# A change to a kernel

A Trainium2 kernel in raw Bass. Each change is traced through the code before it is run; then its result is given, and at the end why.

## The inputs

From the reference program:

~~~python
D_MODEL = 1024
BATCH = 1
SEQ = 256
DEPTH = 2
N_META = 16
D_CONV = 512
CONV_A_WIDTH = 3
DN_HEADS = 4
DN_HEAD_DIM = 128
DN_DIM = DN_HEADS * DN_HEAD_DIM
DN_CONV_WIDTH = 4
DN_CHUNK = 64
D_MIX = D_CONV + DN_DIM
IN_DIM = 3 * D_CONV + 4 * DN_DIM + 2 * DN_HEADS
SWA_HEADS = 16
SWA_KV_HEADS = 4
SWA_HEAD_DIM = 64
SWA_WINDOW = 128
SWA_BLOCK = 128
D_FF = 2816
FFN_CONV_WIDTH = 3
EPS = 1e-6
N_EVEN = (DEPTH + 1) // 2
N_ODD = DEPTH // 2
N_HEADS = 16
HEAD_DIM = D_MODEL // N_HEADS
D_FF_2 = 4 * D_MODEL
N_MIXERS = 2
N_A_LAYERS = (DEPTH + 1) // 2
N_B_LAYERS = DEPTH // 2
NUM_BUCKETS = 32
MAX_DISTANCE = 128
MOBA_BLOCK = 256
MOBA_TOPK = 3
MOBA_Q_CHUNK = 64
DSA_Q_LORA = 256
DSA_KV_LORA = 256
IDX_HEADS = 8
IDX_DIM = 64
DSA_TOPK_MAX = 256
DSA_Q_CHUNK = 128
DSA_IN_DIM = DSA_Q_LORA + DSA_KV_LORA + IDX_DIM + IDX_HEADS
NEG = -1e30
_drawn_inputs = setup_inputs
def setup_inputs(seed=0):
    out = dict(first_inputs(seed))
    for name, value in second_inputs(seed + 1).items():
        if name != "x":
            out[name + "_2"] = value
    return out
def setup_inputs(seed=0):
    import zlib
    import numpy as np
    out = dict(_drawn_inputs(seed))
    spreads = {}
    factors = {'swa_q_norm_w': 5.555,
     'swa_k_norm_w': 5.458,
     'swa_sinks': 8.0,
     'dsa_g_q_2': 3.002,
     'dsa_g_kv_2': 4.969}
    for name, (base, spread) in spreads.items():
        noise = np.random.default_rng([zlib.crc32(name.encode()), seed]).standard_normal(out[name].shape)
        drawn = base * np.exp(spread * noise) if base else spread * noise
        out[name] = __import__('jax').numpy.asarray(drawn.astype(out[name].dtype))
    for name, factor in factors.items():
        out[name] = (out[name] * factor).astype(out[name].dtype)
    return out
~~~

## The kernel

This version passes the check below. Parts that the changes do not touch are left out, as marked.

~~~python
from contextlib import ExitStack
import numpy as np
import concourse.bass as bass
from concourse import mybir
F32 = mybir.dt.float32
F32R = mybir.dt.float32r
ALU = mybir.AluOpType
ACT = mybir.ActivationFunctionType
AX_X = mybir.AxisListType.X
P = 128
D = 1024
KD = D // P
META = 16
SEQ = 256
T = META + SEQ
# ... lines 16 to 18 left out
EPS = 1e-6
NEG = -1e30
GONE = -3e38
TOPK = 64
HEADS = 16
HD = 64
BUCKETS = 32
CH = ((0, META), (META, P), (META + P, P))
# ... lines 27 to 38 left out
RING = 4
BANKS = 4
AHEAD = 3
# ... lines 42 to 62 left out
        self.piece0, self.tile0 = piece0, tile0
# ... lines 64 to 72 left out
LIN, NPIECES = plan()
WIDTHS = [lin.width for lin in LIN.values() for _ in range(lin.pieces)]
IN_UP = 3
def build(nc, x_t, weights, params_d, consts_d, rel_scratch, out_t):
    ctx = ExitStack()
    with ctx:
        sems = {}
        def S(name):
            if name not in sems:
                sems[name] = ctx.enter_context(nc.semaphore(name))
            return sems[name]
# ... lines 84 to 104 left out
        y_hi = sb("y_hi", [P, KD, T], F32R)
        y_lo = sb("y_lo", [P, KD, T], F32R)
# ... lines 107 to 112 left out
        eps = sb("eps", [P, 1])
        gb = sb("gb", [P, 2, IN_UP + T])
        cb = sb("cb", [P, 2, T])
        sg = sb("sg", [P, 2, T])
        vr = sb("vr", [P, 2, T])
        av = sb("av", [P, 2, T])
        small = sb("small", [P, 64])
# ... lines 120 to 135 left out
        def C(name, n=P):
            a, w = CONST_AT[name]
            return cst[0:n, a:a + w]
        def prm_col(name, j=0, n=P):
            a = PARAM_AT[name][0] + j
            return prm[0:n, a:a + 1] if isinstance(a, int) else prm[0:n, bass.ds(a, 1)]
        bank = [ctx.enter_context(nc.psum_tensor(f"bank{i}", [P, 512], F32)) for i in range(8)]
        ident = C("ident")
# ... lines 144 to 148 left out
        evac_done = S("evac_done")
        x_hi_ready, x_lo_ready = S("x_hi_ready"), S("x_lo_ready")
        y_hi_ready, y_lo_ready = S("y_hi_ready"), S("y_lo_ready")
# ... lines 152 to 161 left out
        Y0 = {"mix_out": 0, "swa_out": 8, "moba_out": 16, "dsa_q": 24, "dsa_out": 28}
# ... lines 163 to 196 left out
        def act_round(act, g, i=0, step=RING):
            if g >= END_PIECE:
                return
            slot, turn = at_piece(g, i, step)
            act.wait_ge(landed[slot], 16 * (g // RING + 1) + i * (16 * step // RING))
            if g >= RING:
                act.wait_ge(piece_used, g - RING + 1 + i * step)
            nc.scalar.activation(w_hi[:, slot, 0:WIDTHS[g]], raw[:, slot, 0:WIDTHS[g]],
                                 ACT.Copy).then_inc(hi_ready, 1)
        def dve_rest(dve, g, i=0, step=RING):
            if g >= END_PIECE:
                return
            slot, _ = at_piece(g, i, step)
            dve.wait_ge(hi_ready, g + 1 + i * step)
            nc.vector.tensor_tensor(w_lo[:, slot, 0:WIDTHS[g]], raw[:, slot, 0:WIDTHS[g]],
                                    w_hi[:, slot, 0:WIDTHS[g]].bitcast(F32),
                                    ALU.subtract).then_inc(lo_ready, 1)
        def wait_tile(eng, lin, t, i=0, step=0):
# ... lines 215 to 226 left out
        def pe_tile(pe, lin, t, i=0, step=0, ready=None, part=None):
            a, n = cols(lin.name, t)
            out = tile_bank(lin, t)[:, 0:n]
            part = part or (0, lin.chunks)
            if part[0] == 0 and lin.tile0 + t >= BANKS:
                behind = 2 if lin in (LIN["swa_in"], LIN["moba_in"]) else BANKS
                pe.wait_ge(evac_done, lin.tile0 + t - behind + 1 + i * step)
            for q in range(lin.per_tile):
                g = lin.piece0 + t // lin.per_piece * lin.per_tile + q
                slot = g % RING
                pe.wait_ge(lo_ready, g + 1 + i * (step * lin.per_tile // lin.per_piece))
                k = lin.chunks // lin.per_tile
                for c in range(max(0, part[0] - q * k), min(k, part[1] - q * k)):
                    w0 = (t % lin.per_piece * k + c) * P
                    whi, wlo = w_hi[:, slot, w0:w0 + P], w_lo[:, slot, w0:w0 + P]
                    chunk = q * k + c
                    if ready is not None:
                        ready(chunk)
                    xh, xl = inputs(lin.name, chunk, t)
                    end = chunk == lin.chunks - 1
                    nc.tensor.matmul(out, whi, xh, start=(chunk == 0), stop=False)
                    nc.tensor.matmul(out, whi, xl, start=False, stop=False)
                    mm = nc.tensor.matmul(out, wlo, xh, start=False, stop=end)
                if t % lin.per_piece == lin.per_piece - 1 and part[0] < (q + 1) * k <= part[1]:
                    mm.then_inc(piece_used, 1)
                elif lin.per_piece > 1 and t % lin.per_piece < lin.per_piece - 1:
                    mm.then_inc(S("part_done"), 1)
        def norm_sum(pe, name):
# ... lines 255 to 257 left out
            nc.tensor.matmul(bank[4][:, 0:n], C("ones"), acc[:, a:a + n], start=True,
                             stop=True).then_inc(ms_done, 1)
        def pe_linear(pe, name, tiles=None):
            lin = LIN[name]
            tiles = tiles or lin.tiles
            def ready(c):
                if name in NORMS:
                    pe.wait_ge(x_lo_ready, 8 * NORMS[name] + c + 1)
                elif name in A0:
                    pe.wait_ge(a_lo_ready, A0[name] + c + 1)
                elif name == "dsa_k":
# ... lines 269 to 275 stand in the diff
            for t in range(begun, min(4, tiles)):
                pe_tile(pe, lin, t, ready=ready if t == 0 else None)
                if name == "mix_in" and t == 2:
                    pe.wait_ge(S("ones_loaded"), 16)
                    norm_sum(pe, name)
                if name == "mix_in" and t == 3:
                    pe.wait_ge(loaded, 16)
                    nc.tensor.matmul(bank[7][0:HEADS, 0:VLEN],
                                     prm[0:BUCKETS, PARAM_AT["rel"][0]:PARAM_AT["rel"][0] + HEADS],
                                     C("onehot", BUCKETS), start=True, stop=True).then_inc(S("rel_done"), 1)
# ... lines 286 to 288 left out
            if lin.per_piece == 1 and rounds > 0:
                with pe.Fori(0, rounds) as i:
                    for t in range(4):
                        pe_tile(pe, lin, 4 + t, i, 4)
# ... lines 293 to 295 left out
            for t in rest:
                pe_tile(pe, lin, t)
        def act_std(act, name):
# ... lines 299 to 301 left out
            nc.scalar.activation(std[:, 0:n], bank[4][:, 0:n], ACT.Sqrt, bias=eps[:, 0:1],
                                 scale=1.0 / D).then_inc(std_done, 1)
        def dve_rstd(dve, name):
# ... lines 305 to 307 left out
            nc.vector.reciprocal(rstd[:, 0:n], std[:, 0:n]).then_inc(rstd_done, 1)
# ... lines 309 to 312 left out
        def act_x_hi(act, name, c):
            nc.scalar.activation(x_hi[:, c, :], h[:, c, :], ACT.Copy,
                                 scale=norm_w(name, c)).then_inc(x_hi_ready, 1)
        def dve_x_lo(dve, name, c):
            dve.wait_ge(x_hi_ready, 8 * NORMS[name] + c + 1)
            nc.vector.scalar_tensor_tensor(out=x_lo[:, c, :], in0=h[:, c, :], scalar=norm_w(name, c),
                                           in1=x_hi[:, c, :].bitcast(F32), op0=ALU.mult,
                                           op1=ALU.subtract).then_inc(x_lo_ready, 1)
        pool_count = [0]
        def pool_link(pool, ins):
            pool_count[0] += 1
            ins.then_inc(pool_own, 1)
            pool.wait_ge(pool_own, pool_count[0])
        def pool_squares(pool, c):
            if c == 0:
                ins = nc.gpsimd.tensor_tensor(acc[:], h[:, c, :], h[:, c, :], ALU.mult)
            else:
                pool_link(pool, nc.gpsimd.tensor_tensor(sq[:], h[:, c, :], h[:, c, :], ALU.mult))
                ins = nc.gpsimd.tensor_tensor(acc[:], acc[:], sq[:], ALU.add)
            if c == KD - 1:
                ins.then_inc(acc_done, 1)
# ... lines 334 to 336 left out
        def dve_link(dve, ins):
            dve_count[0] += 1
            ins.then_inc(dve_own, 1)
            dve.wait_ge(dve_own, dve_count[0])
        def act_link(act, ins):
            act_count[0] += 1
            ins.then_inc(act_own, 1)
            act.wait_ge(act_own, act_count[0])
        def dve_resid(dve, name):
# ... lines 346 to 348 left out
            for t in range(lin.tiles):
# ... lines 350 to 354 left out
                nc.vector.tensor_tensor(h[:, t, a:a + n], tile_bank(lin, t)[:, 0:n], h[:, t, a:a + n],
                                        ALU.add).then_inc(evac_done, 1)
# ... lines 357 to 364 left out
        def act_resid(act, name):
            lin = LIN[name]
            for t in range(lin.tiles):
# ... lines 368 to 370 left out
                act.wait_ge(evac_done, lin.tile0 + t + 1)
# ... lines 372 to 393 left out
        def dve_gated(dve, name):
# ... lines 395 to 403 left out
            def low(j, i):
                dve.wait_ge(a_hi_ready, a0 + j + 1 + 2 * i)
                nc.vector.tensor_tensor(a_lo[:, j + 2 * i, c0:], av[:, j % 2, c0:],
                                        a_hi[:, j + 2 * i, c0:].bitcast(F32),
                                        ALU.subtract).then_inc(a_lo_ready, 1)
            def slot_a(j, i):
# ... lines 410 to 416 left out
                nc.vector.tensor_tensor(gb[:, j % 2, IN_UP + g0:], tile_bank(lin, 2 * j)[:, 0:n], rstd[:, g0:],
                                        ALU.mult).then_inc(evac_done, 1)
            def slot_b(j, i):
# ... lines 420 to 422 left out
                nc.vector.scalar_tensor_tensor(out=cb[:, j % 2, c0:], in0=g[:, IN_UP - 1 + c0:IN_UP - 1 + T],
                                               scalar=conv_w(name, 1, j + 2 * i), in1=cb[:, j % 2, c0:],
                                               op0=ALU.mult, op1=ALU.add).then_inc(S("tap2_done"), 1)
                wait_tile(dve, lin, 2 * j + 1, i, 4)
                nc.vector.tensor_tensor(vr[:, j % 2, c0:], tile_bank(lin, 2 * j + 1)[:, 0:T - c0], rstd[:, c0:],
                                        ALU.mult).then_inc(evac_done, 1)
                dve.wait_ge(S("tap2_done"), p0 + j + 1 + 2 * i)
                nc.vector.scalar_tensor_tensor(out=cb[:, j % 2, c0:], in0=g[:, IN_UP - 2 + c0:IN_UP - 2 + T],
                                               scalar=conv_w(name, 0, j + 2 * i), in1=cb[:, j % 2, c0:],
                                               op0=ALU.mult, op1=ALU.add).then_inc(S("conv_done"), 1)
# ... lines 433 to 437 left out
        def act_gated(act, name):
# ... lines 439 to 442 left out
            def high(j, i):
                act.wait_ge(a_ready, p0 + j + 1 + 2 * i)
                nc.scalar.activation(a_hi[:, j + 2 * i, c0:], av[:, j % 2, c0:],
                                     ACT.Copy).then_inc(a_hi_ready, 1)
# ... lines 447 to 452 left out
            def slot_b(j, i):
                act_round(act, lin.piece0 + 2 * j + 1 + AHEAD, i, 4)
                act.wait_ge(evac_done, lin.tile0 + 2 * j + 1 + 4 * i)
                nc.scalar.activation(cb[:, j % 2, c0:], gb[:, j % 2, IN_UP + c0:], ACT.Copy,
                                     scale=conv_w(name, 2, j + 2 * i)).then_inc(S("tap_done"), 1)
# ... lines 458 to 477 left out
        oT = place(where[y_hi.name] + 4 * T, "oT", [P, 4, T])[0]
        pb, _ = place(u_at + 12 * T + 3 * 4 * T, "pb", [P, 2, 512])
        state, _ = place(squares_at + 3 * 3 * 512, "state", [P, 2, 4, P])
        xm, _ = place(u_at + 8 * T, "xm", [P, 2, 512])
        xt, _ = place(u_at + 12 * T + 2 * 4 * T, "xt", [P, 2, 512])
        rr, at = place(where[y_lo.name] + 4 * T, "rr", [P, 512])
        vn, _ = place(at, "vn", [P, 512])
# ... lines 485 to 497 left out
                    slot(t, i)
        def dn_w(tap, f):
            return prm_col("dn_conv", tap * QKV + f)
        INV_BANKS = {1: (bank[0][:, :], bank[5][:, :], bank[6][:, :]),
                     2: (bank[1][:, :], bank[7][:, :], bank[2][:, :]),
                     0: tuple(bank[4][:, 4 * META * i:4 * META * (i + 1)] for i in range(3))}
        BC = (bank[0], bank[1], bank[2], bank[7])
        ROWS = [(x, n) for x in (8, 4) for n in range(3)]
# ... lines 506 to 511 stand in the diff
        p_ready = [S(f"p_ready{n}") for n in range(3)]
        y_done = [S(f"y_done{n}") for n in range(3)]
        xt_ready = [S(f"xt_ready{n}") for n in range(3)]
        def by_head(ap):
            return ap.rearrange("p (h c) -> p h c", h=4)
        def yt_bank(n):
            return INV_BANKS[n][2][:, 0:4 * CH[n][1]]
        def half(ap, level, odd):
            return ap.rearrange("p (g x b) -> p g x b", x=2, b=1 << (level - 1))[:, :, odd, :]
        def odd_of(n, level):
            c = CH[n][1]
# ... lines 523 to 528 left out
        def dve_mix(dve, name):
            lin = LIN[name]
            def conv(t, i, *between):
                g = gb[:, t % 2, :]
                dve.wait_ge(S("mix_tap3"), t + 1 + 4 * i)
                taps = ((2, S("mix_tap2")), (1, S("mix_tap1")), (0, S("mix_conv")))
                for (tap, done), other in zip(taps, between):
                    nc.vector.scalar_tensor_tensor(
                        out=cb[:, t % 2, :], in0=g[:, tap:tap + T], scalar=dn_w(tap, t + 4 * i),
                        in1=cb[:, t % 2, :], op0=ALU.mult, op1=ALU.add).then_inc(done, 1)
# ... lines 539 to 541 left out
            def slot(t, i):
                def read_out():
                    wait_tile(dve, lin, t, i, 4)
                    nc.vector.tensor_tensor(gb[:, t % 2, IN_UP:], tile_bank(lin, t)[:, 0:T], rstd[:],
                                            ALU.mult).then_inc(evac_done, 1)
# ... lines 547 to 554 left out
            def plain(t, dst, n=P):
                wait_tile(dve, lin, t)
                nc.vector.tensor_tensor(dst, tile_bank(lin, t)[0:n, 0:T], rstd[0:n, :],
                                        ALU.mult).then_inc(evac_done, 1)
            def side(k):
                t = SIDE0 + k
                j, part = (k - 4) // 3, (k - 4) % 3
                if k < 4:
                    plain(t, zs[:, k, :])
                else:
                    plain(t, (vr[:, 0, :], vr[:, 1, :], sg[:, 0, :])[part])
                dve_rest(dve, lin.piece0 + t + AHEAD)
                if k < 4:
                    return
                if part == 1 and j:
                    y_low(dve, "mix_out", j - 1, av[:, (j - 1) % 2, :])
                if part == 2:
                    dve.wait_ge(S("glu_tap"), j + 1)
                    g = gb[:, j % 2, :]
                    for tap in (1, 0):
                        dve_link(dve, nc.vector.scalar_tensor_tensor(
                            out=cb[:, j % 2, :], in0=g[:, 1 + tap:1 + tap + T],
                            scalar=prm_col("conv_a", tap * 4 + j), in1=cb[:, j % 2, :],
                            op0=ALU.mult, op1=ALU.add))
                    dve.wait_ge(evac_done, lin.tile0 + t + 1)
                    nc.vector.tensor_tensor(av[:, j % 2, :], cb[:, j % 2, :], sg[:, 0, :],
                                            ALU.mult).then_inc(S("y_ready"), 1)
                if k == SIDES - 1:
                    y_low(dve, "mix_out", 3, av[:, 1, :])
            mix_slots(dve, slot)
            dve.wait_ge(S("rel_done"), 1)
            nc.vector.tensor_tensor(relv[:], bank[7][0:HEADS, 0:VLEN], C("future", HEADS),
                                    ALU.add).then_inc(S("rel_ready"), 1)
# ... lines 588 to 598 left out
            for t0, c in CH:
                nc.vector.tensor_tensor_scan(ba[0:4, t0:t0 + c], C("ones", 4)[:, 0:1].to_broadcast([4, c]),
                                             g3[0:4, t0:t0 + c], 0.0, ALU.mult,
                                             ALU.add).then_inc(S("rows_ready"), 1)
            dve_link(dve, nc.vector.tensor_scalar(g1[32:36, :], g1[32:36, :], 1.0, None, ALU.add))
            nc.vector.reciprocal(ba[32:36, :], g1[32:36, :]).then_inc(S("rows_ready"), 1)
# ... lines 605 to 613 left out
            nc.vector.reciprocal(l2r[0:8, :], l2s[:]).then_inc(S("l2_ready"), 1)
# ... lines 615 to 624 left out
            for n, (t0, c) in enumerate(CH):
                for hd in range(4):
                    ins = nc.vector.tensor_scalar(dm[0:c, n, hd * c:(hd + 1) * c], decb[0:c, hd, t0:t0 + c],
                                                  colsb[0:c, n, hd:hd + 1], 0.0, ALU.subtract, ALU.min)
                ins.then_inc(S("diff_ready"), 1)
                nc.vector.tensor_copy(dlast[:, n, :], decb[:, :, t0 + c - 1]).then_inc(S("dlast_ready"), 1)
            dve.wait_ge(S("dlast_ready"), 3)
            nc.vector.tensor_tensor(kdc[:], dlast[:], colsb[:, :, 0:4], ALU.subtract).then_inc(
# ... lines 633 to 637 left out
            for n, (t0, c) in enumerate(CH):
# ... lines 639 to 648 left out
                dve_link(dve, nc.vector.tensor_tensor(qk_t[0:c, n, 0:w], bank[5 + n][0:c, 0:w],
                                                      dm[0:c, n, 0:w], ALU.mult))
                q3 = qk_t[0:c, n, 0:w].rearrange("p (h c) -> p h c", h=4)
                nc.vector.tensor_tensor(q3, q3, C("incl", c)[:, 0:c].unsqueeze(1).to_broadcast([c, 4, c]),
                                        ALU.mult).then_inc(S("qk_t_ready"), 1)
            side(7)
            for level, n in INVERSE:
                t0, c = CH[n]
                w = 4 * c
                if n == 1 and 2 <= level <= 6:
                    side(7 + level)
                if level == 1:
                    dve.wait_ge(bt_ready[n], 1)
                    nc.vector.tensor_tensor(by_head(xt_of(n)[0:c, 0:w]),
                                            ident[0:c, 0:c].unsqueeze(1).to_broadcast([c, 4, c]),
                                            by_head(bt[0:c, n, 0:w]), ALU.subtract).then_inc(xt_ready[n], 1)
                    if n == 0:
                        side(8)
                    continue
                dve.wait_ge(y_done[n], level - 1)
                if level < LEVELS[n]:
                    x = half(xm_of(n)[0:c, 0:w], level, 0)
                    nc.vector.tensor_tensor(x, x, half(INV_BANKS[n][1][0:c, 0:w], level, 0),
                                            ALU.subtract).then_inc(S("x_ready"), 1)
# ... lines 673 to 718 stand in the diff
                                    ALU.subtract).then_inc(y_lo_ready, 1)
        def act_mix(act, name):
            lin = LIN[name]
            def silu(t, i):
                act.wait_ge(S("mix_conv"), t + 1 + 4 * i)
                nc.scalar.activation(qkv[:, t + 4 * i, :], cb[:, t % 2, :],
                                     ACT.Silu).then_inc(S("mix_silu"), 1)
            def slot(t, i):
                act_round(act, lin.piece0 + t + AHEAD, i, 4)
# ... lines 728 to 733 left out
            def tap3(t, i):
                act.wait_ge(evac_done, lin.tile0 + t + 1 + 4 * i)
                if t > 1:
                    act.wait_ge(S("mix_silu"), t - 1 + 4 * i)
                nc.scalar.activation(cb[:, t % 2, :], gb[:, t % 2, IN_UP:], ACT.Copy,
                                     scale=dn_w(3, t + 4 * i)).then_inc(S("mix_tap3"), 1)
            def side(k):
                t = SIDE0 + k
                j, part = (k - 4) // 3, (k - 4) % 3
                act_round(act, lin.piece0 + t + AHEAD)
                if k < 4:
                    act.wait_ge(evac_done, lin.tile0 + t + 1)
                    nc.scalar.activation(zs[:, k, :], zs[:, k, :], ACT.Silu).then_inc(S("z_ready"), 1)
                elif part == 0 and j:
                    y_high(act, "mix_out", j - 1, av[:, (j - 1) % 2, :], j)
                elif part == 2:
                    act.wait_ge(S("glu_ready"), j + 1)
                    nc.scalar.activation(cb[:, j % 2, :], gb[:, j % 2, IN_UP:], ACT.Copy,
                                         scale=prm_col("conv_a", 8 + j)).then_inc(S("glu_tap"), 1)
                if k == SIDES - 1:
                    y_high(act, "mix_out", 3, av[:, 1, :], 4)
# ... lines 755 to 761 left out
            act.wait_ge(evac_done, lin.tile0 + BA + 1)
            act_link(act, nc.scalar.activation(g1[0:4, :], braw[0:4, :], ACT.Abs,
                                               bias=prm_col("dt_bias", 0, 4)))
# ... lines 765 to 767 left out
            nc.scalar.activation(g2[0:4, :], g1[0:4, :], ACT.Ln, bias=1.0).then_inc(S("gates_act"), 1)
# ... lines 769 to 771 left out
            nc.scalar.activation(l2s[:], bank[5][0:8, 0:T], ACT.Sqrt, bias=eps[0:8, 0:1],
                                 scale=1.0).then_inc(S("l2_std"), 1)
            side(4)
            for hd in range(4):
                act.wait_ge(S("bc_done"), hd + 1)
                nc.scalar.activation(decb[:, hd, :], BC[hd][:, 0:T], ACT.Copy).then_inc(
                    S("decb_ready"), 1)
                nc.scalar.activation(expb[:, hd, :], BC[hd][:, 0:T], ACT.Exp).then_inc(
# ... lines 780 to 784 left out
            nc.scalar.activation(glast[:], dlast[:], ACT.Exp).then_inc(S("exps_ready"), 1)
# ... lines 786 to 791 left out
            side(6)
            for i, (x, n) in enumerate(ROWS):
                c = CH[n][1]
                if i == 3:
                    act.wait_ge(S("qk_t_ready"), 3)
                    side(7)
                act.wait_ge(S("rows_done"), i + 1)
                for hd in range(4):
                    hs = slice(hd * P, (hd + 1) * P)
                    ins = nc.scalar.activation(
                        (bv if x == 8 else kd)[0:c, n, hs], bank[4 - 4 * (i % 2)][0:c, hs], ACT.Copy,
                        scale=colsb[0:c, n, 32 + hd:33 + hd] if x == 8 else kdc[0:c, n, hd:hd + 1])
                ins.then_inc(S("rows_read"), 1)
            for level, n in INVERSE:
                t0, c = CH[n]
                w = 4 * c
                act.wait_ge(p_done[n], level)
                if level == 1:
                    nc.scalar.activation(xm_of(n)[0:c, 0:w], INV_BANKS[n][0][0:c, 0:w],
                                         ACT.Copy).then_inc(p_ready[n], 1)
                else:
                    act.wait_ge(S("cleared"), 4)
                    nc.scalar.activation(half(p_of(n)[0:c, 0:w], level, 0), half(INV_BANKS[n][0][0:c, 0:w], level, 0),
# ... lines 815 to 834 stand in the diff
            act.wait_ge(S("y_ready"), count)
            nc.scalar.activation(y_hi[:, c, a:a + n], y, ACT.Copy).then_inc(y_hi_ready, 1)
        def pool_mix(pool, name):
            nc.gpsimd.memset(ba[:], 0.0).then_inc(S("cleared"), 1)
            nc.gpsimd.memset(colsb[:], 0.0).then_inc(S("cleared"), 1)
            nc.gpsimd.memset(l2r[:], 0.0).then_inc(S("cleared"), 1)
            for f in range(8):
                pool.wait_ge(S("mix_silu"), f + 1)
                nc.gpsimd.tensor_tensor(sqb[:, f, :], qkv[:, f, :], qkv[:, f, :],
                                        ALU.mult).then_inc(S("sqk_ready"), 1)
            def glu(j):
                pool.wait_ge(evac_done, LIN[name].tile0 + A0_TILE + 3 * j + 2)
                nc.gpsimd.tensor_tensor(gb[:, j % 2, IN_UP:], vr[:, 0, :], vr[:, 1, :],
                                        ALU.mult).then_inc(S("glu_ready"), 1)
# ... lines 849 to 851 left out
            nc.gpsimd.tensor_tensor(expb[:], qkv[:, 0:4, :], expb[:], ALU.mult).then_inc(S("qd_ready"), 1)
            for level, n in INVERSE:
                t0, c = CH[n]
# ... lines 855 to 861 left out
                m = C("levels", c)[:, (level - 1) * P:(level - 1) * P + c]
                nc.gpsimd.tensor_tensor(by_head(bt[0:c, n, 0:w]), by_head(a_t[0:c, n, 0:w]),
                                        m.unsqueeze(1).to_broadcast([c, 4, c]),
                                        ALU.mult).then_inc(bt_ready[n], 1)
                if (level, n) == (1, 0):
                    nc.gpsimd.memset(pb0[:], 0.0)
                    nc.gpsimd.memset(pb[:], 0.0).then_inc(S("cleared"), 1)
                    pool.wait_ge(S("cleared"), 4)
                if level >= 3 and n == (0 if level <= LEVELS[0] else 2):
                    for m in (1, 2, 0):
                        if level <= LEVELS[m]:
                            pool.wait_ge(y_done[m], level - 2)
# ... lines 874 to 881 stand in the diff
            pe_linear(pe, name, SIDE0)
            def side(k):
                if k >= 4:
                    pe.wait_ge(evac_done, lin.tile0 + SIDE0 + k)
                pe_tile(pe, lin, SIDE0 + k)
            for k in range(4):
                side(k)
            for f in range(8):
                pe.wait_ge(S("sqk_ready"), f + 1)
                mm = nc.tensor.matmul(bank[5][0:8, 0:T], C("head128")[:, 7 - f:15 - f], sqb[:, f, :],
                                      start=(f == 0), stop=(f == 7))
            mm.then_inc(S("l2_sum"), 1)
            side(4)
            pe.wait_ge(S("rows_ready"), 4)
            for n, (t0, c) in enumerate(CH):
                tr = nc.tensor.transpose(bank[6][0:c, n * 36:(n + 1) * 36], ba[0:36, t0:t0 + c],
                                         ident[0:36, 0:36])
            tr.then_inc(S("cols_ps"), 1)
            for b in range(16):
                if b == 8:
                    side(5)
# ... lines 903 to 923 left out
            for i, (x, n) in enumerate(ROWS):
                t0, c = CH[n]
# ... lines 926 to 934 left out
            for level in range(1, 8):
                for n in (1, 2, 0):
                    if level > LEVELS[n]:
                        continue
                    t0, c = CH[n]
                    pbank = INV_BANKS[n][0]
                    if level == 1:
                        pe.wait_ge(xt_ready[n], 1)
                        for hd in range(4):
                            hs = slice(hd * c, (hd + 1) * c)
                            mm = nc.tensor.transpose(pbank[0:c, hs], xt_of(n)[0:c, hs], ident[0:c, 0:c])
                    else:
# ... lines 947 to 951 left out
                        for hd in range(4):
                            hs = slice(hd * c, (hd + 1) * c)
                            mm = nc.tensor.matmul(half(pbank[0:c, hs], level, 0), bt[0:c, n, hs],
                                                  half(xm_of(n)[0:c, hs], level, 0), start=True, stop=True)
                    mm.then_inc(p_done[n], 1)
                if level <= 5:
                    side(8 + level)
                for n in (1, 2, 0):
                    if level == 1 or level > LEVELS[n]:
                        continue
                    t0, c = CH[n]
                    pe.wait_ge(p_ready[n], level)
                    if level >= 3:
                        pe.wait_ge(S("odd_zero"), INVERSE.index((level, n)) - 5)
                    p = p_of(n)
                    for hd in range(4):
                        hs = slice(hd * c, (hd + 1) * c)
                        if level < LEVELS[n]:
                            nc.tensor.matmul(half(INV_BANKS[n][1][0:c, hs], level, 0), xt_of(n)[0:c, hs],
                                             half(p[0:c, hs], level, 0), start=True, stop=True)
# ... lines 972 to 977 stand in the diff
                    for hd in range(4):
# ... lines 979 to 984 stand in the diff
                    hs = slice(hd * P, (hd + 1) * P)
# ... lines 986 to 991 stand in the diff
                        pe.wait_ge(p_ready[0], LEVELS[0])
                    for hd in range(4):
                        hs = slice(hd * P, (hd + 1) * P)
                        mm = nc.tensor.matmul(bank[4][:, hs], kd[0:c, n, hs], vn[0:c, hs],
# ... lines 996 to 1024 stand in the diff
                self.slots, self.score_banks, self.outs, self.masked = slots, score_banks, outs, masked
                self.name, self.y, self.wa, self.wb = name, y, wa, wb
                self.first, self.extra = first, extra
                self.c0 = wa + extra
                self.q, self.k, self.v = q, k, v
                self.bias_a, self.bias_b, self.scale = bias_a, bias_b, scale
                self.sm, self.pt, self.st = tiles
# ... lines 1032 to 1072 left out
        def pair_values(pe, at, p, extra=None):
            at.wait(pe, "pt", 2 * p + 2)
            if p >= len(at.outs):
                pe.wait_ge(y_lo_ready, Y0[at.y] + p - len(at.outs) + 1)
# ... lines 1077 to 1085 left out
        def pair_reduce(dve, at, p):
            for j in range(2):
# ... lines 1088 to 1095 left out
                for (x, c0, w), src, bias in zip(at.parts(), (0, at.wa), (at.bias_a(u), at.bias_b(u))):
                    nc.vector.tensor_tensor_reduce(
                        out=at.slot(u)[:, c0:c0 + w], in0=at.score_bank(u)[:, src:src + w], in1=bias,
                        scale=at.scale(u, x), scalar=GONE, op0=ALU.add, op1=ALU.max,
# ... lines 1100 to 1104 left out
        def pair_norm(dve, at, p):
            for j in range(2):
                u = 2 * p + j
                at.wait(dve, "exp", 2 * u + 2)
                nc.vector.reciprocal(at.st[:, u, 6:8], at.st[:, u, 4:6]).then_inc(at.s["rec"], 1)
# ... lines 1110 to 1120 left out
        def pair_low(dve, at, p):
            dve.wait_ge(y_hi_ready, Y0[at.y] + p + 1)
            nc.vector.tensor_tensor(y_lo[:, p, META:T], at.out(p)[:, 0:SEQ],
                                    y_hi[:, p, META:T].bitcast(F32), ALU.subtract).then_inc(y_lo_ready, 1)
# ... lines 1125 to 1159 left out
        SWA_EARLY = 6
# ... lines 1161 to 1243 left out
        def act_swa(act, name):
            lin = LIN[name]
            def squares_mean(t):
                act.wait_ge(S("rq_sum"), t + 1)
                nc.scalar.activation(msm[:, 2 * t:2 * t + 2], bank[7][0:META, 64 + 2 * t:66 + 2 * t], ACT.Copy,
                                     bias=EPS, scale=1.0 / HD).then_inc(S("ms_ready"), 1)
                nc.scalar.activation(msv[:, 4 * t:4 * t + 4], bank[7][:, 4 * t:4 * t + 4], ACT.Copy, bias=EPS,
                                     scale=1.0 / HD).then_inc(S("ms_ready"), 1)
# ... lines 1252 to 1256 left out
            nc.scalar.activation(ks4[:], bank[5][0:4, 0:T], ACT.Sqrt, bias=eps[0:4, 0:1],
                                 scale=1.0 / HD).then_inc(S("swa_act"), 1)
# ... lines 1259 to 1327 left out
        def pe_swa(pe, name):
# ... lines 1329 to 1382 left out
            def early(c):
                pe.wait_ge(y_lo_ready, Y0["swa_out"] + c + 1)
# ... lines 1385 to 1425 left out
        MOBA_EARLY = 7
# ... lines 1427 to 1497 left out
        def pe_moba(pe, name):
# ... lines 1499 to 1508 left out
            def early(c):
                pe.wait_ge(y_lo_ready, Y0["moba_out"] + c + 1)
# ... lines 1511 to 1677 left out
        def act_dsa(act, name):
            lin, q, k, v = LIN[name], LIN["dsa_q"], LIN["dsa_k"], LIN["dsa_v"]
            def deviations(g):
                act.wait_ge(S("c_sum"), g + 1)
                nc.scalar.activation(c_std[:, 2 * g:2 * g + 2], bank[6][:, 384 + 2 * g:386 + 2 * g], ACT.Sqrt,
                                     bias=eps[:, 0:1], scale=1.0 / (2 * P)).then_inc(S("c_std_ready"), 1)
# ... lines 1684 to 1687 left out
            def keep(lin, t, dst, scale=1.0):
                wait_tile(act, lin, t)
                nc.scalar.activation(dst, tile_bank(lin, t)[:, 0:SEQ], ACT.Copy,
                                     scale=scale).then_inc(evac_done, 1)
# ... lines 1692 to 1734 left out
            for b in range(4):
                ins = nc.scalar.activation(vrow_d[:, b // 2, 512 * (b % 2):512 * (b % 2 + 1)], bank[4 + b][:],
# ... lines 1737 to 1752 left out
        def pe_dsa(pe, name):
# ... lines 1754 to 1822 left out
            def early(c):
                pe.wait_ge(y_lo_ready, Y0["dsa_out"] + c + 1)
# ... lines 1825 to 2002 left out
    lin = LIN[name]
# ... lines 2004 to 2089 left out
~~~

## The check

Each version is built for the chip and then run in the instruction-level simulator with its race detector on. The run must end, and the outputs must be finite and agree with the reference within bounds. A version can fail by a data race, a semaphore race, a deadlock, NaN or inf, wrong values, a read of memory that it has not written, or a refusal by the build. The simulator fills memory that was never written with NaN and refuses most reads of bytes that still belong to an earlier tile.

## Change 1, to the kernel above

~~~diff
--- before.py
+++ after.py
@@ -269,7 +269,7 @@
                     pe.wait_ge(y_lo_ready, Y0["dsa_q"] + 2 + c + 1)
                 else:
                     pe.wait_ge(y_lo_ready, Y0[name] + c + 1)
-            begun, chunk = {"swa_out": (2, SWA_EARLY), "moba_out": (3, MOBA_EARLY),
+            begun, chunk = {"mix_out": (3, MIX_EARLY), "swa_out": (2, SWA_EARLY), "moba_out": (3, MOBA_EARLY),
                             "dsa_out": (3, DSA_EARLY)}.get(name, (0, 0))
             for t in range(begun):
                 pe_tile(pe, lin, t, ready=ready if t == 0 else None, part=(chunk, KD))
@@ -506,6 +506,9 @@
         SIDE0 = 13
         SIDES = 16
         LEVELS = {0: 4, 1: 7, 2: 7}
+        MIX_EARLY = 3
+        o_std, o_rec = small[:, 40:52], small[:, 52:64]
+        O_SPREAD = (bank[6], bank[7], bank[4])
         INVERSE = [(level, n) for level in range(1, 8) for n in (1, 2, 0) if level <= LEVELS[n]]
         bt_ready = [S(f"bt_ready{n}") for n in range(3)]
         p_done = [S(f"p_done{n}") for n in range(3)]
@@ -673,46 +676,83 @@
                 x = half(xt_of(n)[0:c, 0:w], level, 1)
                 nc.vector.tensor_tensor(x, x, half(yt_bank(n)[0:c, :], level, 1),
                                         ALU.subtract).then_inc(xt_ready[n], 1)
+            def state_of(n):
+                dve.wait_ge(S("su_done"), n + 1)
+                for hd in range(4):
+                    hs = slice(hd * P, (hd + 1) * P)
+                    if n == 0:
+                        ins = nc.vector.tensor_copy(state[:, 0, hd, :], bank[4][:, hs])
+                    else:
+                        ins = nc.vector.scalar_tensor_tensor(
+                            out=state[:, n, hd, :], in0=state[:, n - 1, hd, :], scalar=glast[:, n, hd:hd + 1],
+                            in1=bank[4][:, hs], op0=ALU.mult, op1=ALU.add)
+                ins.then_inc(S("state_ready"), 1)
+            def residual(n):
+                c = CH[n][1]
+                dve.wait_ge(S("ks_done"), n)
+                for hd in range(4):
+                    hs = slice(hd * P, (hd + 1) * P)
+                    ins = nc.vector.scalar_tensor_tensor(
+                        out=rr[0:c, hs], in0=bank[0][0:c, hs], scalar=negc[0:c, n, hd:hd + 1],
+                        in1=bv[0:c, n, hs], op0=ALU.mult, op1=ALU.add)
+                ins.then_inc(S("r_ready"), 1)
+            def gated(n):
+                t0, c = CH[n]
+                dve.wait_ge(S("o_ready"), n + 1)
+                nc.vector.scalar_tensor_tensor(
+                    out=zs[:, :, t0:t0 + c], in0=oT[:, :, t0:t0 + c], scalar=prm_col("dn_norm"),
+                    in1=zs[:, :, t0:t0 + c], op0=ALU.mult, op1=ALU.mult).then_inc(S("oz_ready"), 1)
+            def o_reciprocal(n):
+                c = CH[n][1]
+                dve.wait_ge(S("on_std"), n + 1)
+                nc.vector.reciprocal(o_rec[0:c, 4 * n:4 * n + 4],
+                                     o_std[0:c, 4 * n:4 * n + 4]).then_inc(S("on_ready"), 1)
+            def o_scaled(n):
+                t0, c = CH[n]
+                dve.wait_ge(S("oz_ready"), n + 1)
+                dve.wait_ge(S("on_bc"), n + 1)
+                nc.vector.tensor_tensor(zs[:, :, t0:t0 + c], zs[:, :, t0:t0 + c], by_head(O_SPREAD[n][:, 0:4 * c]),
+                                        ALU.mult).then_inc(S("on_out"), 1)
+            def o_low(n):
+                t0, c = CH[n]
+                dve.wait_ge(*((S("on_hi"), n + 1) if n < 2 else (y_hi_ready, Y0["mix_out"] + 8)))
+                ins = nc.vector.tensor_tensor(y_lo[:, 4:8, t0:t0 + c], zs[:, :, t0:t0 + c],
+                                              y_hi[:, 4:8, t0:t0 + c].bitcast(F32), ALU.subtract)
+                if n == 2:
+                    ins.then_inc(y_lo_ready, 4)
             dve.wait_ge(S("rows_read"), 6)
             dve.wait_ge(S("negc_ready"), 1)
-            for n, (t0, c) in enumerate(CH):
-                if n:
-                    dve.wait_ge(S("ks_done"), n)
-                    for hd in range(4):
-                        hs = slice(hd * P, (hd + 1) * P)
-                        ins = nc.vector.scalar_tensor_tensor(
-                            out=rr[0:c, hs], in0=bank[0][0:c, hs], scalar=negc[0:c, n, hd:hd + 1],
-                            in1=bv[0:c, n, hs], op0=ALU.mult, op1=ALU.add)
-                    ins.then_inc(S("r_ready"), 1)
-                if n < 2:
-                    dve.wait_ge(S("su_done"), n + 1)
-                    for hd in range(4):
-                        hs = slice(hd * P, (hd + 1) * P)
-                        if n == 0:
-                            ins = nc.vector.tensor_copy(state[:, 0, hd, :], bank[4][:, hs])
-                        else:
-                            ins = nc.vector.scalar_tensor_tensor(
-                                out=state[:, n, hd, :], in0=state[:, n - 1, hd, :], scalar=glast[:, n, hd:hd + 1],
-                                in1=bank[4][:, hs], op0=ALU.mult, op1=ALU.add)
-                    ins.then_inc(S("state_ready"), 1)
-                    dve.wait_ge(S("state_ready"), n + 1)
-            dve.wait_ge(S("o_ready"), 3)
             dve.wait_ge(S("z_ready"), 4)
-            for hd in range(4):
-                nc.vector.scalar_tensor_tensor(out=zs[:, hd, :], in0=oT[:, hd, :], scalar=prm_col("dn_norm"),
-                                               in1=zs[:, hd, :], op0=ALU.mult,
-                                               op1=ALU.mult).then_inc(S("oz_ready"), 1)
-            side(14)
-            dve.wait_ge(S("on_std"), 1)
-            nc.vector.reciprocal(l2r[0:4, :], l2s[0:4, :]).then_inc(S("on_ready"), 1)
-            side(15)
-            dve.wait_ge(S("oz_ready"), 4)
-            for hd in range(4):
-                dve.wait_ge(S("on_bc"), hd + 1)
-                nc.vector.tensor_tensor(zs[:, hd, :], zs[:, hd, :], bank[4 + hd][:, 0:T],
-                                        ALU.mult).then_inc(S("y_ready"), 1)
-            for hd in range(4):
-                y_low(dve, "mix_out", 4 + hd, zs[:, hd, :])
+            dve_rest(dve, lin.piece0 + SIDE0 + 14 + AHEAD)
+            state_of(0)
+            gated(0)
+            residual(1)
+            plain(SIDE0 + 14, vr[:, 1, :])
+            dve.wait_ge(S("state_ready"), 1)
+            state_of(1)
+            y_low(dve, "mix_out", 2, av[:, 0, :])
+            o_reciprocal(0)
+            residual(2)
+            dve_rest(dve, lin.piece0 + SIDE0 + 15 + AHEAD)
+            gated(1)
+            o_reciprocal(1)
+            dve.wait_ge(S("glu_tap"), 4)
+            for tap in (1, 0):
+                dve_link(dve, nc.vector.scalar_tensor_tensor(
+                    out=cb[:, 1, :], in0=gb[:, 1, 1 + tap:1 + tap + T],
+                    scalar=prm_col("conv_a", tap * 4 + 3), in1=cb[:, 1, :],
+                    op0=ALU.mult, op1=ALU.add))
+            gated(2)
+            plain(SIDE0 + 15, sg[:, 0, :])
+            dve.wait_ge(evac_done, lin.tile0 + SIDE0 + 16)
+            nc.vector.tensor_tensor(av[:, 1, :], cb[:, 1, :], sg[:, 0, :], ALU.mult).then_inc(S("y_ready"), 1)
+            o_reciprocal(2)
+            o_scaled(0)
+            o_scaled(1)
+            y_low(dve, "mix_out", 3, av[:, 1, :])
+            o_scaled(2)
+            for n in range(3):
+                o_low(n)
         def y_low(dve, name, c, y, a=0, n=T):
             dve.wait_ge(y_hi_ready, Y0[name] + c + 1)
             nc.vector.tensor_tensor(y_lo[:, c, a:a + n], y, y_hi[:, c, a:a + n].bitcast(F32),
@@ -815,20 +855,34 @@
                                          ACT.Copy).then_inc(p_ready[n], 1)
                 if level <= 6 and n == (0 if level <= LEVELS[0] else 2):
                     side(7 + level)
+            def o_deviation(n):
+                c = CH[n][1]
+                act.wait_ge(S("on_sum"), n + 1)
+                nc.scalar.activation(o_std[0:c, 4 * n:4 * n + 4], bank[5][0:c, 4 * n:4 * n + 4], ACT.Sqrt,
+                                     bias=eps[0:c, 0:1], scale=1.0 / P).then_inc(S("on_std"), 1)
+            act_round(act, lin.piece0 + SIDE0 + 14 + AHEAD)
             for n, (t0, c) in enumerate(CH):
                 act.wait_ge(S("vn_done"), n + 1)
                 nc.scalar.activation(vn[0:c, :], bank[1][0:c, :], ACT.Copy).then_inc(S("vn_ready"), 1)
+                if n == 1:
+                    act_round(act, lin.piece0 + SIDE0 + 15 + AHEAD)
+                if n == 2:
+                    o_deviation(1)
                 act.wait_ge(S("ot_done"), n + 1)
-                nc.scalar.activation(oT[:, :, t0:t0 + c], bank[2][:, 0:4 * c].rearrange(
-                    "p (h c) -> p h c", h=4), ACT.Copy).then_inc(S("o_ready"), 1)
-                if n == 2:
-                    side(14)
-            act.wait_ge(S("on_sum"), 1)
-            nc.scalar.activation(l2s[0:4, :], bank[5][0:4, 0:T], ACT.Sqrt, bias=eps[0:4, 0:1],
-                                 scale=1.0 / P).then_inc(S("on_std"), 1)
-            side(15)
-            for hd in range(4):
-                y_high(act, "mix_out", 4 + hd, zs[:, hd, :], 5 + hd)
+                o = by_head(bank[2][:, 0:4 * c])
+                nc.scalar.activation(oT[:, :, t0:t0 + c], o, ACT.Copy).then_inc(S("o_ready"), 1)
+                nc.scalar.activation(qkv[:, 8:12, t0:t0 + c], o, ACT.Square).then_inc(S("osq_ready"), 1)
+                if n == 1:
+                    o_deviation(0)
+                    act.wait_ge(S("glu_ready"), 4)
+                    nc.scalar.activation(cb[:, 1, :], gb[:, 1, IN_UP:], ACT.Copy,
+                                         scale=prm_col("conv_a", 8 + 3)).then_inc(S("glu_tap"), 1)
+            o_deviation(2)
+            y_high(act, "mix_out", 3, av[:, 1, :], 4)
+            for n, (t0, c) in enumerate(CH):
+                act.wait_ge(S("on_out"), n + 1)
+                nc.scalar.activation(y_hi[:, 4:8, t0:t0 + c], zs[:, :, t0:t0 + c], ACT.Copy).then_inc(
+                    *((S("on_hi"), 1) if n < 2 else (y_hi_ready, 4)))
         def p_of(n):
             return pb0[:, :] if n == 0 else pb[:, n - 1, :]
         def y_high(act, name, c, y, count, a=0, n=T):
@@ -874,8 +928,6 @@
                             nc.gpsimd.memset(odd_of(m, level - 1), 0.0).then_inc(S("odd_zero"), 1)
                 if (level, n) in ((2, 0), (5, 2)):
                     glu(1 + (2, 5).index(level))
-            pool.wait_ge(S("o_ready"), 3)
-            nc.gpsimd.tensor_tensor(qkv[:, 8:12, :], oT[:], oT[:], ALU.mult).then_inc(S("osq_ready"), 1)
             glu(3)
         def pe_mix(pe, name):
             lin = LIN[name]
@@ -972,6 +1024,28 @@
                         mm = nc.tensor.matmul(half(yt_bank(n)[0:c, hs], level, 1), p[0:c, hs],
                                               half(xt_of(n)[0:c, hs], level, 1), start=True, stop=True)
                     mm.then_inc(y_done[n], 1)
+            out = LIN["mix_out"]
+            def side_part(k, a, b):
+                if a == 0:
+                    pe.wait_ge(evac_done, lin.tile0 + SIDE0 + k)
+                pe_tile(pe, lin, SIDE0 + k, part=(a, b))
+            def o_sums(n):
+                t0, c = CH[n]
+                pe.wait_ge(S("osq_ready"), n + 1)
+                for hd in range(4):
+                    mm = nc.tensor.matmul(bank[5][0:c, 4 * n + hd:4 * n + hd + 1], qkv[:, 8 + hd, t0:t0 + c],
+                                          C("ones")[:, 0:1], start=True, stop=True)
+                mm.then_inc(S("on_sum"), 1)
+            def o_spread(n):
+                c = CH[n][1]
+                pe.wait_ge(S("on_ready"), n + 1)
+                for hd in range(4):
+                    mm = nc.tensor.matmul(O_SPREAD[n][:, hd * c:(hd + 1) * c],
+                                          o_rec[0:c, 4 * n + hd:4 * n + hd + 1].to_broadcast([c, P]),
+                                          ident[0:c, 0:c], start=True, stop=True)
+                mm.then_inc(S("on_bc"), 1)
+            def early(c):
+                pe.wait_ge(y_lo_ready, Y0["mix_out"] + c + 1)
             for n, (t0, c) in enumerate(CH):
                 if n:
                     pe.wait_ge(S("state_ready"), n)
@@ -979,6 +1053,8 @@
                         mm = nc.tensor.matmul(bank[0][0:c, hd * P:(hd + 1) * P], qkv[:, 4 + hd, t0:t0 + c],
                                               state[:, n - 1, hd, :], start=True, stop=True)
                     mm.then_inc(S("ks_done"), 1)
+                    side_part(13 + n, *((3, 6), (0, 3))[n - 1])
+                    o_sums(n - 1)
                     pe.wait_ge(S("r_ready"), n)
                 pe.wait_ge(xt_ready[n], LEVELS[n])
                 for hd in range(4):
@@ -986,6 +1062,9 @@
                     mm = nc.tensor.matmul(bank[1][0:c, hs], xt_of(n)[0:c, hd * c:(hd + 1) * c],
                                           rr[0:c, hs] if n else bv[0:c, n, hs], start=True, stop=True)
                 mm.then_inc(S("vn_done"), 1)
+                side_part(*((14, 0, 2), (14, 6, 8), (15, 3, 5))[n])
+                if n == 2:
+                    o_spread(0)
                 pe.wait_ge(S("vn_ready"), n + 1)
                 if n < 2:
                     if n == 0:
@@ -996,29 +1075,30 @@
                                               start=True, stop=True)
                     mm.then_inc(S("su_done"), 1)
                 if n:
-                    pe.wait_ge(S("o_ready"), n)
+                    pe.wait_ge(S("osq_ready"), n)
                     pe.wait_ge(S("qd_ready"), 1)
                 else:
                     pe.wait_ge(xt_ready[2], LEVELS[2])
                 for hd in range(4):
-                    out = bank[2][:, hd * c:(hd + 1) * c]
+                    ot = bank[2][:, hd * c:(hd + 1) * c]
                     if n:
-                        nc.tensor.matmul(out, state[:, n - 1, hd, :], expb[:, hd, t0:t0 + c], start=True,
+                        nc.tensor.matmul(ot, state[:, n - 1, hd, :], expb[:, hd, t0:t0 + c], start=True,
                                          stop=False)
-                    mm = nc.tensor.matmul(out, vn[0:c, hd * P:(hd + 1) * P],
+                    mm = nc.tensor.matmul(ot, vn[0:c, hd * P:(hd + 1) * P],
                                           qk_t[0:c, n, hd * c:(hd + 1) * c], start=(n == 0), stop=True)
                 mm.then_inc(S("ot_done"), 1)
-            side(14)
-            pe.wait_ge(S("osq_ready"), 1)
-            for hd in range(4):
-                mm = nc.tensor.matmul(bank[5][0:4, 0:T], C("head128")[:, 7 - hd:11 - hd],
-                                      qkv[:, 8 + hd, :], start=(hd == 0), stop=(hd == 3))
-            mm.then_inc(S("on_sum"), 1)
-            side(15)
-            pe.wait_ge(S("on_ready"), 1)
-            for hd in range(4):
-                nc.tensor.matmul(bank[4 + hd][:, 0:T], ident[:, hd:hd + 1].to_broadcast([P, P]),
-                                 l2r[:], start=True, stop=True).then_inc(S("on_bc"), 1)
+                if n == 0:
+                    side_part(14, 2, 3)
+            side_part(15, 5, 8)
+            o_spread(1)
+            pe_tile(pe, out, 0, ready=early, part=(0, MIX_EARLY))
+            o_sums(2)
+            pe.wait_ge(S("osq_ready"), 3)
+            pe_tile(pe, out, 1, part=(0, MIX_EARLY))
+            pe.wait_ge(S("state_ready"), 2)
+            o_spread(2)
+            pe.wait_ge(evac_done, lin.tile0 + SIDE0 + SIDES)
+            pe_tile(pe, out, 2, part=(0, MIX_EARLY))
         class Pairs:
             def __init__(self, name, y, wa, wb, first, extra, q, k, v, bias_a, bias_b, scale, tiles,
                          slots=4, score_banks=((bank[2], bank[3]),), outs=(bank[6],), masked=False):
~~~

### Trace

1. The diff, hunk by hunk.
 - `pe_linear`: `mix_out` now starts with three begun tiles.
 - Constants: `MIX_EARLY = 3`, `o_std`/`o_rec` in `small[:, 40:64]`, `O_SPREAD` on banks 6, 7, 4.
 - `dve_mix` tail: per-chunk `state_of`, `residual`, `gated`, `o_reciprocal`, `o_scaled`, `o_low`; sides 14 and 15 are spelled out.
 - `act_mix` tail: `Square` into `qkv[:, 8:12]`, `o_deviation` from bank 5, `y_hi` by chunk, `on_hi`.
 - `pool_mix`: the square of `oT` is removed.
 - `pe_mix`: `side_part`, `o_sums` (bank 5), `o_spread`, early `mix_out` tiles.

2. Do the split accumulations cover each chunk once? Side 14 gets (0,2), (2,3), (3,6), (6,8). Side 15 gets (0,3), (3,5), (5,8). With k=8 only the part ending at 8 meets `part[0] < (q + 1) * k <= part[1]`, so `piece_used` rises once per tile. For `mix_out`, tiles 0 to 2 take (0,3) early and (3,8) in `pe_linear`; the full loop resumes at t=3. The split is complete.

3. Are weights supplied? The sides shown imply 29 input tiles, so `mix_out` begins at piece 29. Side 13 makes piece 29, and the new calls make 30 and 31. `act_round` of 31 waits `piece_used` 28, which is tile 27. PE completes it with `side_part(14, 6, 8)` at n=1, before it needs `vn_ready` 2. ACT reaches that round after posting `vn_ready` 2. No cycle there.

4. Is there a deadlock among DVE, ACT and PE? At n=1 PE needs `state_ready` 1, `osq_ready` 1 and `r_ready` 1. DVE supplies state, gated, residual in order, and `gated(0)` needs `o_ready` 1 from `ot_done` 1. DVE then evacuates tile 27, which Pool `glu(3)` needs, and ACT waits `glu_ready` 4. DVE `state_of(1)` needs `su_done` 2, posted after `vn_ready` 2, which ACT has already issued. At n=2 `o_spread(0)` needs `on_ready` 1, which precedes `residual(2)`. The end runs `o_spread(1)`, tile 0 (`y_lo_ready` 3), `o_sums(2)`, tile 1, `o_spread(2)`. DVE's `o_reciprocal(2)` needs only `o_sums(2)`. All of these waits can be met.

5. Aliases: `oT` starts 4*T elements into `y_hi`, which fits chunks 4 to 7; `rr` and `vn` sit likewise in `y_lo`. Could `y_hi[:, 4:8, t0:t0+c]` overwrite an unread `oT`? ACT waits `on_out` n+1, after DVE waited `oz_ready` n+1, which is `gated(n)`'s read of those columns. Could `o_low` overwrite `vn`? `gated(2)` waited `o_ready` 3, behind `ot_done` 3, the last PE reader. Both are ordered.

6. Same-engine reads on DVE: the Trainium skill's Vector page says the drain does not protect a read after write. `state_of(1)` has `wait_ge(S("state_ready"), 1)`. `o_scaled` has `oz_ready`. `o_low` waits on ACT's reading of the scaled `zs`. The taps use `dve_link`, and the final product waits `evac_done` for `sg`. These close.

7. Arithmetic of the new norm: `o_sums` multiplies the transposed squares by a ones column, giving [c,1] per head. `o_spread` uses stationary `o_rec` broadcast [c,P] against the identity, giving [P,c] with column t holding rec[t]. The scale 1/P before the square root matches. Widths reach 512 in banks 7 and 4. Values look right.

8. Bank reuse for `O_SPREAD`: banks 6 and 7 belonged to the inverse, finished by the `xt_ready` waits. Bank 4 was read by `state_of(1)`, and PE waits `state_ready` 2 first. `mix_out` tile 0 follows `vn_ready` 3 and tile 1 follows `osq_ready` 3. Tile 2 follows the last evacuation. Closed, as far as the omitted `tile_bank` allows.

9. Bank 5: is each `o_sums` write ordered against each `o_deviation` read? ACT at n=1 issues `Square ... then_inc(S("osq_ready"), 1)`, making it 2, and only afterwards `o_deviation(0)`, reading `bank[5][0:16, 0:4]`. PE at n=2 waits `state_ready` 2, writes bank 0, and runs `side_part(15, 0, 3)` behind `evac_done` 28 and an old piece. It then runs `o_sums(1)`, which waits `osq_ready` 2 and writes `bank[5][0:128, 4:8]`.

10. Does any of those waits imply `on_std` 1? `state_ready` 2 and `evac_done` 28 come from DVE before its `o_reciprocal(0)`, so before DVE waits `on_std` 1. `osq_ready` 2 is posted before the read. `r_ready` 2 and `on_ready` 1 are waited only after `o_sums(1)`. So nothing orders the ACT read of bank 5 with the PE write, and both touch partitions 0 to 31. The Trainium skill's PSUM page says a TensorE write with a ScalarE access to one bank and quadrant collides even at disjoint columns.

11. The neighbouring pair is ordered: `o_deviation(1)` stands before the third `Square`, so `osq_ready` 3 in `o_sums(2)` covers it. `o_deviation(2)` has no later sums. The gap is only between chunks 0 and 1. In time the read probably starts early, while PE still has bank 0 and side matmuls to run; the columns are disjoint, so values would survive without a real overlap.

12. Remaining places: `y_ready` now ends at 4 rather than 8. A later user of the omitted lines that counts from 8 would hang; no printed line shows one. `small[:, 40:64]` may have other users in omitted lines. The increments of 4 go with thresholds 5 to 8, and `o_low(2)` is the last of three in-queue writes.

13. Forecast: the dataflow and values hold up on the printed lines. The fault met first is the unordered bank 5 pair, `o_deviation(0)` against `o_sums(1)`. It is an ordering gap on every schedule but an actual overlap only on some, so a check by bytes or by actual overlap could let it through.

Verdict before the run: it fails with a data race (chance of passing: 46 in 100).

### Result

The version failed with a data race.

~~~text
PsumBankConflict: PSUM bank conflict (core 0): PE WRITE(bank5) and the earlier Activation READ(bank5) both use PSUM bank 5, partitions 0-31, and nothing orders them: the earlier instruction is Activation instruction #153 and engine PE is only synchronized with Activation instructions through #152.
Prior Instruction I-1335 : ACT Activation wait:S[on_sum]>=1 out=[dt.float32@small_69_set+40:[[64, 16], [1, 4]]] in=[dt.float32@bank5_set:[[512, 16], [1, 4]], dt.float32@eps_63_set:[[1, 16], [1, 1]], 0.0078125, 0] func=ActivationFunctionType.Sqrt  update:S[on_std]++1
Current Instruction I-6619 :  PE Matmult wait:S[osq_ready]>=2 out=[dt.float32@bank5_set+4:[[512, 128], [1, 1]]] in=[dt.float32@cst_58_set+128:[[2919, 128], [1, 1]], dt.float32@qkv_77_set+2192:[[3264, 128], [1, 128]]] start_tensor_calc=True stop_tensor_calc=True tile_size=(128, 128) tile_position=(0, 0) 
~~~

## Trying a fix

Steps 9 and 10 found it. Activation #153, I-1335, is `o_deviation(0)` reading bank 5; I-6619 is the first matmul of `o_sums(1)`. Its `osq_ready` 2 reaches #152, the `Square`. For `osq_ready` 2 to cover it, the read must precede that increment, as `o_deviation(1)` already precedes `osq_ready` 3.

~~~diff
--- before.py
+++ after.py
@@ -867,6 +867,6 @@
                 if n == 1:
                     act_round(act, lin.piece0 + SIDE0 + 15 + AHEAD)
-                if n == 2:
-                    o_deviation(1)
+                if n:
+                    o_deviation(n - 1)
                 act.wait_ge(S("ot_done"), n + 1)
                 o = by_head(bank[2][:, 0:4 * c])
@@ -874,5 +874,4 @@
                 nc.scalar.activation(qkv[:, 8:12, t0:t0 + c], o, ACT.Square).then_inc(S("osq_ready"), 1)
                 if n == 1:
-                    o_deviation(0)
                     act.wait_ge(S("glu_ready"), 4)
                     nc.scalar.activation(cb[:, 1, :], gb[:, 1, IN_UP:], ACT.Copy,
~~~

`o_deviation(0)` now stands before the second `Square`, so `osq_ready` 2 covers its read of bank 5. It adds no cycle: PE issues `o_sums(0)` before the matmuls that post `vn_done` 2, which ACT has already awaited. `on_std` only rises earlier. The count of every semaphore stays. The remaining risk is a second fault that the first hid, in `small[:, 40:64]`, the `y_ready` total or the left-out bank assignment. Chance of passing: 82 in 100.

The patched version passed the check.

The pass confirms that the race is gone and that no second fault hid behind it in the simulator; the patched version was not run on a chip. The patch cures the fault by ACT's queue order together with the `osq_ready` wait that `o_sums` already had. It adds no wait: `on_sum` 1 is posted before `vn_done` 2, which ACT has already passed. It gives up only the chunk 1 copy and `Square` running ahead of `o_deviation(0)`. No other printed place needs mending.

## Why change 1 failed

The rule that decides the case is per bank and quadrant: a TensorE write and a ScalarE read of one bank on the same 32 partitions need an order, even at disjoint columns. It comes from the message and from the Trainium skill's PSUM page, by which a real overlap on a chip raises `PSUM_COLLISION` and can corrupt the read. Before the change one four-matmul group wrote the sums of all chunks to `bank[5][0:4, 0:T]` and ACT read them once, so no later chunk's sums could meet the read.

The trace in hindsight. The forecast was right. Steps 9 and 10 decided it: they placed the read after the increment to 2 and eliminated every other wait.
One false wording: step 4, "`o_reciprocal(2)` needs only `o_sums(2)`". It waits for `on_std` 3, posted by ACT's `o_deviation(2)`, and stands behind `gated(2)` and the last `plain`. Those waits can be met, so the no-deadlock finding stands.
The result settles step 13's doubt about a check by bytes: the conflict is by bank and partitions. The patched version's pass settles the doubts of step 12 about `y_ready` and `small` for the simulator. Step 8 leaned on the omitted `tile_bank`, step 12 on omitted users, and step 3 assumed that `mix_in` pieces start at 0.

To carry over. When one per-sequence PSUM reduction is split into chunks sharing a bank and a 32-partition quadrant, check that each later TensorE write waits for a semaphore posted by the previous chunk's read itself, by a compute instruction or a drain behind it on the reader's queue, or by an instruction on another engine that has waited for one of these, even at disjoint columns. An increment posted by an earlier instruction on the reader's queue does not cover that read.
